# A change to a kernel

A Trainium2 kernel in Tile. Each change is traced through the code before it is run; then its result is given, and at the end why.

## The inputs

From the reference program:

~~~python
D_MODEL = 1024
BATCH = 1
SEQ = 2048
DEPTH = 1
D_MIX = D_MODEL
HEAD_DIM = 64
ATTN_WIDTH = D_MIX // 2
ATTN_HEADS = ATTN_WIDTH // HEAD_DIM
CONV_DIM = D_MIX - ATTN_WIDTH
CONV_GROUPS = 8
CONV_K = 3
D_FF = 2816
BLOCK_Q = 128
EPS = 1e-6
N_MOD = 6
IN_SPLITS = (ATTN_WIDTH, 2 * ATTN_WIDTH, 3 * ATTN_WIDTH, 3 * ATTN_WIDTH + ATTN_HEADS,
             3 * ATTN_WIDTH + ATTN_HEADS + CONV_DIM, 3 * ATTN_WIDTH + ATTN_HEADS + 2 * CONV_DIM)
D_IN = 3 * ATTN_WIDTH + ATTN_HEADS + 3 * CONV_DIM
kernel_name = "hymba_fox_shortconv_convffn_adaln"
_drawn_inputs = setup_inputs
def setup_inputs(seed: int = 0) -> dict:
    key = jax.random.key(seed)
    ks = jax.random.split(key, 16)
    f32 = jnp.float32
    nrm = lambda k, shape, std: jax.random.normal(k, shape, f32) * std
    return {
        "x": nrm(ks[0], (BATCH, SEQ, D_MODEL), 1.0),
        "c": nrm(ks[1], (BATCH, D_MODEL), 1.0),
        "w_ada": nrm(ks[2], (DEPTH, D_MODEL, N_MOD * D_MODEL), 0.5 * D_MODEL ** -0.5),
        "b_ada": nrm(ks[3], (DEPTH, N_MOD * D_MODEL), 0.02),
        "norm1_g": 1.0 + nrm(ks[4], (DEPTH, D_MODEL), 0.02),
        "w_in": nrm(ks[5], (DEPTH, D_MODEL, D_IN), D_MODEL ** -0.5),
        "b_forget": jax.random.uniform(ks[6], (DEPTH, ATTN_HEADS), f32, 1.0, 4.0),
        "q_norm_g": 1.0 + nrm(ks[7], (DEPTH, HEAD_DIM), 0.02),
        "k_norm_g": 1.0 + nrm(ks[8], (DEPTH, HEAD_DIM), 0.02),
        "conv_mix_w": nrm(ks[9], (DEPTH, CONV_K, CONV_DIM), CONV_K ** -0.5),
        "w_out": nrm(ks[10], (DEPTH, D_MIX, D_MODEL), D_MIX ** -0.5),
        "norm2_g": 1.0 + nrm(ks[11], (DEPTH, D_MODEL), 0.02),
        "w_up": nrm(ks[12], (DEPTH, D_MODEL, 2 * D_FF), D_MODEL ** -0.5),
        "ffn_conv_w": nrm(ks[13], (DEPTH, CONV_K, 2 * D_FF), CONV_K ** -0.5),
        "w_down": nrm(ks[14], (DEPTH, D_FF, D_MODEL), D_FF ** -0.5),
    }
def setup_inputs(seed=0):
    import zlib
    import numpy as np
    out = dict(_drawn_inputs(seed))
    spreads = {}
    factors = {'norm1_g': 6.038,
     'q_norm_g': 200.0,
     'k_norm_g': 200.0,
     'norm2_g': 63.172,
     'b_forget': 57.136}
    for name, (base, spread) in spreads.items():
        noise = np.random.default_rng([zlib.crc32(name.encode()), seed]).standard_normal(out[name].shape)
        drawn = base * np.exp(spread * noise) if base else spread * noise
        out[name] = __import__('jax').numpy.asarray(drawn.astype(out[name].dtype))
    for name, factor in factors.items():
        out[name] = (out[name] * factor).astype(out[name].dtype)
    return out
~~~

## The kernel

This version passes the check below. Parts that the changes do not touch are left out, as marked.

~~~python
from contextlib import ExitStack
from itertools import chain
import concourse.bass as bass
import concourse.tile as tile
from concourse import mybir
from concourse.masks import make_identity
from concourse._compat import with_exitstack
F32 = mybir.dt.float32
F32R = mybir.dt.float32r
F16 = mybir.dt.float16
BF16 = mybir.dt.bfloat16
I32 = mybir.dt.int32
AF = mybir.ActivationFunctionType
ALU = mybir.AluOpType
AX = mybir.AxisListType
PSUM = bass.MemoryType.PSUM
DRAM = bass.MemoryType.DRAM
P = 128
S = 2048
D = 1024
H = 8
DH = 64
AW = 512
CD = 512
DFF = 2816
# ... lines 26 to 31 stand in the diff
WU = (NT + 1) * P
WB = 9
LEAD = 1
GROUP = 2
MID = 7
HS = 1.0
LINES = 528
NTEMP = 7
@with_exitstack
def kernel_body(
    ctx: ExitStack,
    tc: tile.TileContext,
    x: bass.AP,
    c: bass.AP,
    w_ada: bass.AP,
    b_ada: bass.AP,
    norm1_g: bass.AP,
    w_in: bass.AP,
# ... lines 50 to 57 left out
    w_down: bass.AP,
    out: bass.AP,
):
    nc = tc.nc
    V, A, G, T = nc.vector, nc.scalar, nc.gpsimd, nc.tensor
    x, c, out = x[0], c[0:1], out[0]
    w_ada, b_ada, w_in, w_out, w_up, w_down = w_ada[0], b_ada[0:1], w_in[0], w_out[0], w_up[0], w_down[0]
    b_forget, ffn_conv_w, conv_mix_w = b_forget[0:1], ffn_conv_w[0], conv_mix_w[0]
    const = ctx.enter_context(tc.tile_pool(name="const", bufs=1))
    edge = ctx.enter_context(tc.tile_pool(name="edge", bufs=1, side="right"))
    edge.tile([P, 120], F32, name="edge")
    dram = ctx.enter_context(tc.tile_pool(name="dram", bufs=1, space=DRAM))
    q_hi = dram.tile([P, 4, S], F16, name="q_hi")
    q_lo = dram.tile([P, 4, S], F16, name="q_lo")
    k_hi = dram.tile([P, 4, S], F16, name="k_hi")
    k_lo = dram.tile([P, 4, S], F16, name="k_lo")
    v_sc = dram.tile([S, AW], F32, name="v_sc")
    v16_sc = dram.tile([4, S, 2, P], F16, name="v16_sc")
    nf_sc = dram.tile([H, S], F32, name="nf_sc")
# ... lines 77 to 83 stand in the diff
    V.tensor_copy(ident_b, ident)
    ones = const.tile([P, P], F32, name="ones")
    V.memset(ones, 1.0)
    maskb = const.tile([P, P], BF16, name="maskb")
    V.memset(maskb, 0.0)
    G.affine_select(out=maskb, in_=maskb, pattern=[[-1, P]], compare_op=ALU.is_ge, fill=NEG, base=0, channel_multiplier=1)
    cst = const.tile([P, P], F32, name="cst")
    g2n = const.tile([P, KD], F32, name="g2n")
    fcw = const.tile([P, 132], F32, name="fcw")
    a1 = const.tile([P, KD], F32, name="a1")
    sh1 = const.tile([P, KD], F32, name="sh1")
    a2 = const.tile([P, KD], F32, name="a2")
    sh2 = const.tile([P, KD], F32, name="sh2")
    cact = const.tile([P, KD], F32, name="cact")
    gq = const.tile([P, 2], F32, name="gq")
    qk = cst[:, 96:102]
    rg = cst[:, 104:112]
    gates = const.tile([P, 2 * D], F32, name="gates")
    halo = const.tile([P, 2 * NPAIR, 2], F32, name="halo")
    G.memset(halo, 0.0)
# ... lines 104 to 108 left out
    def rsqrt_steps(pool, v, n, tag):
# ... lines 110 to 112 left out
        yield V.tensor_scalar(b, v.bitcast(I32), 1, None, op0=ALU.logical_shift_right)
        yield V.tensor_scalar(y.bitcast(I32), b, -1.0, 1597463007.0, op0=ALU.mult, op1=ALU.add)
        yield V.tensor_scalar(v, v, -0.5, None, op0=ALU.mult)
        for it in range(3):
            yield V.tensor_tensor(t, y, y, op=ALU.mult)
            yield V.tensor_tensor(t, t, v, op=ALU.mult)
            yield V.scalar_tensor_tensor(v if it == 2 else y, t, 1.5, y, op0=ALU.add, op1=ALU.mult)
    def rsqrt(*args):
        for _ in rsqrt_steps(*args):
            pass
    def pool_copy(dst, src):
        G.tensor_scalar(dst, src, 1.0, 0.0, op0=ALU.mult, op1=ALU.add)
    K = tc.keep_in_program_order
    def mm3(acc, ah, al, bh, bl, first, last, pin=True):
        for a, b, st, sp in ((ah, bh, first, False), (ah, bl, False, False), (al, bh, False, last)):
            ins = T.matmul(acc, lhsT=a, rhs=b, start=st, stop=sp)
            if pin:
                K(ins)
    st = ExitStack()
    end = ctx.enter_context(ExitStack())
    with ExitStack() as ph:
        hap = tc.tile_pool(name="ha", bufs=1, side="right")
        ha = hap.__enter__()
        wpool = ph.enter_context(tc.tile_pool(name="wpool", bufs=8))
        ps_t = ph.enter_context(tc.tile_pool(name="ps_t", bufs=2, space=PSUM))
        ps_m = ph.enter_context(tc.tile_pool(name="ps_m", bufs=6, space=PSUM))
        h_hi = [[None] * 4 for _ in range(KD)]
        h_lo = [[None] * 4 for _ in range(KD)]
        def alloc_h(pool, chunks):
            for k in range(KD):
                for i in chunks:
                    h_hi[k][i] = pool.tile([P, 512], F32R, name=f"hh{k}_{i}")
                    h_lo[k][i] = pool.tile([P, 512], F32R, name=f"hl{k}_{i}")
        alloc_h(ha, (0, 1))
        def w_slice(src, shape):
            raw = wpool.tile(shape, F32, tag="wr", name="wr", bufs=4)
            nc.sync.dma_start(raw, src)
            return w_split(raw, shape)
        def w_split(raw, shape, eng=V):
            hi, lo = [
                wpool.tile([P, LINES], F32R, tag=t, name=t)[:, 0 : AW + H] if shape[1] == AW + H else wpool.tile(shape, F32R, tag=t, name=t)
                for t in ("wh", "wl")
            ]
            A.activation(hi, raw, AF.Copy)
            eng.tensor_tensor(lo, raw, hi.bitcast(F32), op=ALU.subtract)
            return hi, lo
        with ExitStack() as pa:
            ap = pa.enter_context(tc.tile_pool(name="ap", bufs=1, side="right"))
# ... lines 161 to 167 left out
            rows = lambda v: v.rearrange("a (r k) -> (a r) k", k=P)
            nc.sync.dma_start(sm[64:72, :], rows(c))
            nc.sync.dma_start(sm[0:48, :], rows(b_ada))
            nc.sync.dma_start(sm[48:56, :], rows(norm1_g))
            x_t = []
            def load_x(ch):
                for i in range(4 * ch, 4 * ch + 4):
                    x_t.append((wap_pool if ch == 1 else ap).tile([P, D], F32, tag="x", name="x_t", bufs=4))
# ... lines 176 to 178 left out
            T.transpose(pt[:, 0:P], sm, ident)
# ... lines 180 to 182 left out
            A.activation(ce, cc, AF.Exp, scale=-1.0)
            V.tensor_scalar(ce, ce, 1.0, None, op0=ALU.add)
# ... lines 185 to 187 left out
            V.scalar_tensor_tensor(bg, cst[:, KD : 2 * KD], 1.0, cst[:, 48:56], op0=ALU.add, op1=ALU.mult)
            wv = []
            def modulation(j, other=()):
                other = iter(other)
                pmod = ps_t.tile([P, 512], F32, tag="tr", name="pmod")
                wa = wap_pool.tile([P, KD, 2 * P], F32, tag="wa", name="wa")
                for s in range(2):
                    nc.sync.dma_start(
                        wa[:, :, s * P : (s + 1) * P],
                        w_ada[:, s * D + j * P : s * D + (j + 1) * P].rearrange("(k p) n -> p k n", p=P),
                    )
                raw = wap_pool.tile([P, LINES], F32, tag="wvr", name="wvr", bufs=4)[:, 0 : AW + H]
                nc.sync.dma_start(raw, w_in[j * P : (j + 1) * P, 2 * AW : 3 * AW + H])
                acc = [wap_pool.tile([P, 2 * P], F32, tag=f"mo{e}", name="acc", bufs=2) for e in range(2)]
                for k in range(KD):
                    a = acc[k % 2]
                    if k < 2:
                        K(V.tensor_scalar(a, wa[:, k, :], cact[:, k : k + 1], None, op0=ALU.mult))
                    else:
                        K(V.scalar_tensor_tensor(a, wa[:, k, :], cact[:, k : k + 1], a, op0=ALU.mult, op1=ALU.add))
                    for _ in range(2):
                        for ins in other:
                            K(ins)
                            break
                for ins in other:
                    K(ins)
                for s in range(2):
                    for e in range(2):
                        K(T.matmul(
                            pmod[:, s : s + 1], lhsT=acc[e][:, s * P : (s + 1) * P], rhs=ones[:, 0:1], start=e == 0, stop=e == 1
                        ))
                K(A.activation(sh1[:, j : j + 1], pmod[:, 0:1], AF.Identity, bias=cst[:, j : j + 1]))
                K(A.activation(
# ... lines 221 to 223 left out
                wv.append(w_split(raw, [P, AW + H]))
            def normalize(ch):
                ss = ap.tile([P, 16], F32, tag="ss", name="ss", bufs=2)[:, 0:4]
                for t in range(4):
                    i = ch * 4 + t
                    junk = ap.tile([P, D], BF16, tag="junk", name="junk")
                    K(A.activation(junk, x_t[i], AF.Square, accum_out=ss[:, t : t + 1]))
                yield V.tensor_scalar(ss, ss, 1.0 / D, EPS, op0=ALU.mult, op1=ALU.add)
                yield from rsqrt_steps(ap, ss, 4, "r")
                for t in range(4):
                    i = ch * 4 + t
                    if ch < 1 and t % 2:
                        G.tensor_scalar(x_t[i], x_t[i], ss[:, t : t + 1], 0.0, op0=ALU.mult, op1=ALU.add)
                    else:
                        K(V.tensor_scalar(x_t[i], x_t[i], ss[:, t : t + 1], None, op0=ALU.mult))
            def transpose_in(ch, k):
                pt = ps_t.tile([P, 512], F32, tag="tr", name="pt")
                for t in range(4):
                    K(T.transpose(pt[:, t * P : (t + 1) * P], x_t[ch * 4 + t][:, k * P : (k + 1) * P], ident))
                hf32 = ap.tile([P, 512], F32, tag="hf", name="hf32", bufs=2)
                K(A.activation(hf32, pt, AF.Identity, bias=sh1[:, k : k + 1], scale=a1[:, k : k + 1]))
                if ch:
                    pool_copy(h_hi[k][ch], hf32)
                else:
                    K(A.activation(h_hi[k][ch], hf32, AF.Copy))
                rest = lambda: K(V.tensor_tensor(h_lo[k][ch], hf32, h_hi[k][ch].bitcast(F32), op=ALU.subtract))
# ... lines 250 to 252 left out
            def value_products(pv, ch, t, k):
                ah, al = h_hi[k][ch][:, t * P : (t + 1) * P], h_lo[k][ch][:, t * P : (t + 1) * P]
                for n in range(2):
                    bh, bl = wv[k][0][:, n * 260 : (n + 1) * 260], wv[k][1][:, n * 260 : (n + 1) * 260]
                    mm3(pv[n][:, 0:260], ah, al, bh, bl, k == 0, k == KD - 1)
# ... lines 258 to 260 left out
            early = [[ps_m.tile([P, 512], F32, tag="mm", name="pv") for _ in range(2)] for _ in range(3)]
            for k in range(KD + 2):
# ... lines 263 to 268 left out
                if k == KD - 1:
# ... lines 270 to 272 left out
                    next(norms)
# ... lines 274 to 278 left out
            nc.sync.dma_start(sm3[56:64, :], rows(norm2_g))
            nc.sync.dma_start(sm3[72:84, :], rows(conv_mix_w))
            for i, g in enumerate((q_norm_g, k_norm_g)):
                for j in range(2):
                    nc.sync.dma_start(sm3[84 + i : 85 + i, j * DH : (j + 1) * DH], g)
            fr = rows(ffn_conv_w)
            nc.sync.dma_start(sm2, fr[0:P, :])
            nc.sync.dma_start(sm3[86:90, :], fr[P:132, :])
            for ch in range(4):
# ... lines 288 to 290 left out
                if ch == 2:
                    load_x(3)
                    for g, col in ((0, 2 * D), (1, 5 * D)):
                        nc.sync.dma_start(gates[:, g * D : (g + 1) * D], b_ada[0, col : col + D].partition_broadcast(P))
                for t in range(4):
# ... lines 296 to 300 left out
                    else:
                        pv = [ps_m.tile([P, 512], F32, tag="mm", name="pv") for _ in range(2)]
                        for k in range(KD):
                            value_products(pv, ch, t, k)
                            first = {3: 1, 6: 2, 11: 3}
                            if i in first and k >= 4:
                                transpose_in(first[i], k - 4)
                            elif i - 1 in first and k < 4:
                                transpose_in(first[i - 1], k + 4)
                            elif (i, k) == (4, 4):
# ... lines 311 to 315 left out
                    K(A.activation(vt[:, 0:260], pv[0][:, 0:260], AF.Copy))
# ... lines 317 to 329 left out
        bp = ph.enter_context(tc.tile_pool(name="bp", bufs=2))
# ... lines 331 to 336 left out
        V.tensor_tensor(e_, e_, f2, op=ALU.max)
        A.activation(e_, e_, AF.Exp, scale=-1.0)
        V.tensor_scalar(s_, e_, 2.0, None, op0=ALU.add)
        V.reciprocal(s_, s_)
        V.tensor_tensor(s_, s_, e_, op=ALU.mult)
        V.tensor_tensor(e_, s_, s_, op=ALU.mult)
# ... lines 343 to 345 left out
        V.scalar_tensor_tensor(p_, p_, 1.0, s_, op0=ALU.add, op1=ALU.mult)
        V.tensor_scalar(e_, f2, 0.0, None, op0=ALU.min)
        V.scalar_tensor_tensor(f2, p_, -2.0, e_, op0=ALU.mult, op1=ALU.add)
        tri = bp.tile(n, F32, tag="p_", name="tri", bufs=1)
        G.affine_select(out=tri, in_=ones, pattern=[[1, P]], compare_op=ALU.is_ge, fill=0.0, base=0, channel_multiplier=-1)
# ... lines 351 to 431 left out
        def project(w, col, gain, dst_hi, dst_lo, hooks, lull, following):
# ... lines 433 to 447 left out
            for i in range(NT):
                ch, t = divmod(i, 4)
                acc = ps_m.tile([P, 512], F32, tag="mm", name="acc")
# ... lines 451 to 488 left out
        def modulate(m):
            col, q = ((3, 0), (4, 1), (2, 2), (5, 3))[m // 4][0] * D, m % 4
            acc = bp.tile([P, 256], F32, tag="mo", name="mo", bufs=2)
# ... lines 492 to 512 left out
            def rows():
# ... lines 514 to 569 left out
        def load_head(h):
            pr, r0 = h // 2, (h % 2) * DH
            r1 = r0 + DH
            tiles, steps = [], []
# ... lines 574 to 584 left out
        for j in range(4):
# ... lines 586 to 589 left out
            for ch in range(4):
                if j == 3 and ch == 2:
                    hap.__exit__(None, None, None)
                    sp = st.enter_context(tc.tile_pool(name="sp", bufs=2, side="right"))
                    head, steps = load_head(0)
# ... lines 595 to 597 left out
                for name in ("x", "c", "b"):
                    pr[name] = ps_m.tile([P, 512], F32, tag="mm", name="pr")
                    for k in range(KD):
                        wh, wl = w[name][k // 4]
# ... lines 602 to 630 left out
    fb = end.enter_context(tc.tile_pool(name="fb", bufs=1))
    rim = fb.tile([P, 32], F32, name="rim")
    sums, om, osc, oinv = rim[:, 0:16], rim[:, 16:18], rim[:, 18:20], rim[:, 20:21]
    def raw_tile():
        return fq.tile([P, 1024], F32, tag="raw", name="raw", bufs=4)
    def pair_tiles():
        return (
            fq.tile([P, 1024], F32R, tag="hi", name="hi", bufs=4),
            fq.tile([P, 1024], F32R, tag="lo", name="lo", bufs=4),
# ... lines 640 to 643 left out
    wo, kept, src, wp, mp = {}, {}, {}, {}, {}
    def load_out(n):
        hf, k = n // 8, order[n % 8]
        n0 = hf * 512
        wo[k, hf] = t = fb.tile([P, 512], F32, tag=f"wo{k}{hf}", name="wo")
        K(nc.sync.dma_start(t, w_out[k * P : (k + 1) * P, n0 : n0 + 512]))
        if n == 0:
            wo["junk"] = fb.tile([P, 1024], BF16, tag="src7", name="junk")
# ... lines 652 to 661 left out
        pt = pool.tile([P, 512], F32, tag="x", name="pt")
# ... lines 663 to 666 left out
        pt = pool.tile([P, 512], F32, tag="x", name="pt")
# ... lines 668 to 670 left out
        K(V.tensor_scalar(bits, bits, 0x7F800000, None, op0=ALU.bitwise_and))
        K(V.reciprocal(osc, osc))
        K(V.tensor_scalar(bits, bits, 0x7F800000, None, op0=ALU.bitwise_and))
        K(V.tensor_scalar(osc, osc, 16384.0, None, op0=ALU.mult))
# ... lines 675 to 677 left out
    def load_mixed(Q, i):
        k, cols = order[i], slice(Q * 512, (Q + 1) * 512)
        src[Q, k] = fb.tile([P, 512], F32, tag=f"src{i}", name="src")
        K(nc.sync.dma_start(src[Q, k], m_at[k][:, cols] if k < 4 else m_cv[k - 4][:, cols]))
    def scaled_pair(tile, raw, scale):
        hi, lo = tile[:, 0:512], tile[:, 512:1024]
        K(A.activation(hi, raw, AF.Copy, scale=scale))
        K(V.scalar_tensor_tensor(lo, raw, scale, hi, op0=ALU.mult, op1=ALU.subtract))
        return hi, lo
    def prepare(Q, hf, i):
        k = order[i]
        if Q == 0:
            if i % 2 == 0:
                wp["two"] = fq.tile([P, 2048], F16, tag=("hi", "lo")[hf], name="wp", bufs=4)
            n0 = i % 2 * 1024
            wp[k, hf] = scaled_pair(wp["two"][:, n0 : n0 + 1024], wo[k, hf], osc[:, 1:2])
        if hf == 0:
            mp[Q, k] = scaled_pair(fb.tile([P, 1024], F16, tag=f"wo{k}{Q % 2}", name="mp"), src[Q, k], osc[:, 0:1])
            if Q < 3:
                load_mixed(Q + 1, i)
    def mixed():
        todo = [(Q, hf, i) for Q in range(4) for hf in range(2) for i in range(8)]
        prepare(*todo[0])
        ready = 1
        yield
        for n, (Q, hf, i) in enumerate(todo):
            n0, k = hf * 512, order[i]
            rows = [slice((Q * 4 + t) * P, (Q * 4 + t + 1) * P) for t in range(4)]
            while ready < min(n + (3 if n < 14 else 5), 64):
                prepare(*todo[ready])
                ready += 1
            if hf == 0 and i == 2:
                if Q < 3:
                    kept[Q] = [wide_temp()[:, 0:D] if Q == 1 else raw_tile() for _ in range(4)]
                    for xp, r in zip(kept[Q], rows):
                        K(nc.sync.dma_start(xp, x[r, :]))
            if Q == 3 and i == 2:
                kept[3] = [fb.tile([P, 512], F32, tag=f"src{4 * hf + t}", name="x_q") for t in range(4)]
                for xp, r in zip(kept[3], rows):
                    K(nc.sync.dma_start(xp, x[r, n0 : n0 + 512]))
            if i == 0:
                acc = [ps_d.tile([P, 512], F32, tag="d", name="acc") for _ in range(4)]
            if i != 6:
                for t in range(4):
                    for e in (i,) if i < 7 else (6, 7):
                        a, b = [m[:, t * P : (t + 1) * P] for m in mp[Q, order[e]]]
                        mm3(acc[t], a, b, *wp[order[e], hf], e == 0, e == 7)
            if i == 7:
                for t in range(4):
                    xp = kept[Q][t][:, n0 : n0 + 512] if Q < 3 else kept[Q][t]
                    K(V.scalar_tensor_tensor(xp, acc[t], oinv, xp, op0=ALU.mult, op1=ALU.add))
                    if Q == 3:
                        G.dma_start(x1_sc[Q * 4 + t][:, n0 : n0 + 512], xp)
                    elif hf:
                        G.dma_start(x1_sc[Q * 4 + t], kept[Q][t])
            yield
    with ExitStack() as ph:
        cs = ph.enter_context(tc.tile_pool(name="cs", bufs=6))
        cp = ph.enter_context(tc.tile_pool(name="cp", bufs=2))
        ps_s = st.enter_context(tc.tile_pool(name="ps_s", bufs=4, space=PSUM, side="right"))
# ... lines 738 to 748 left out
        for h in range(H):
            for u in range(NT // 2):
                rows = [], []
                for p, i in enumerate((NT - 1 - u, u)):
                    w = (i + 1) * P
                    for c0 in range(0, w, 512):
                        rows[p].append((h, u, p, i, c0, min(w - c0, 512), c0 + 512 >= w))
                for n in range(4):
                    chunks += [r[n] for r in rows if n < len(r)]
        products = []
        def product(g):
            if len(products) > g:
                return
            while len(products) < min(g + GROUP, len(chunks)):
                h, u, _, i, c0, cw, last = chunks[len(products)]
# ... lines 764 to 766 left out
                K(T.matmul(ps[:, 0:cw], lhsT=qt, rhs=kh[:, c0 : c0 + cw], start=True, stop=False))
                K(T.matmul(ps[:, 0:cw], lhsT=qt, rhs=kl[:, c0 : c0 + cw], start=False, stop=not last))
                if last:
                    K(T.matmul(ps[:, cw - P : cw], lhsT=ident_b, rhs=maskb, start=False, stop=True))
                products.append(ps)
        taken[0] = 0
        def scores(un):
# ... lines 774 to 779 left out
            while taken[0] < len(chunks) and chunks[taken[0]][:2] == (un["h"], un["u"]):
                _, _, p, i, c0, cw, last = chunks[taken[0]]
# ... lines 782 to 787 left out
                K(V.tensor_tensor_reduce(
                    out=s_t[:, o0 + c0 : o0 + c0 + cw], in0=ps[:, 0:cw], in1=nf[:, c0 : c0 + cw], scale=1.0,
                    scalar=-3.0e38 if g == 0 else mx[:, p, g - 1 : g],
                    op0=ALU.add, op1=ALU.max, accum_out=mx[:, p, g : g + 1],
                ))
                if last:
# ... lines 794 to 796 left out
        def weights(un):
            s_t = un["s"]
            nb = cs.tile([P, 2], F32, tag="nb", name="nb")
            K(A.activation(nb, un["mx"], AF.Copy, scale=qk[:, 5:6], bias=LN_PS))
            for p, (_, n, b0) in enumerate(un["parts"]):
                cols = s_t[:, b0 * P : (b0 + n) * P]
                K(A.activation(cols, cols, AF.Exp, bias=nb[:, p : p + 1], scale=qk[:, 4:5], accum_out=un["l"][:, p : p + 1]))
                yield
            un["wide"] = wide = cp.tile([P, 2, WU - WB * P], F16, tag="wide", name="wide", bufs=3)
        def turn(un):
# ... lines 807 to 811 left out
            K(G.tensor_scalar(wide[:, 0, :], s_t[:, WB * P : WU], 1.0, 0.0, op0=ALU.mult, op1=ALU.add))
            K(G.tensor_tensor(wide[:, 1, :], s_t[:, WB * P : WU], wide[:, 0, :], op=ALU.subtract))
            nc.sync.dma_start_transpose(far.rearrange("p a b n -> p (a b) n"), wide.rearrange("p a n -> p (a n)"))
            late = []
            def blocks(b0):
                nb = min(4, WB - b0)
                pt = ps_x.tile([P, 512], F32, tag="x", name="pt")
                for b in range(nb):
                    K(T.transpose(pt[:, b * P : (b + 1) * P], s_t[:, (b0 + b) * P : (b0 + b + 1) * P], ident))
                th, tl = [near[:, a, b0 : b0 + nb, :].rearrange("p b n -> p (b n)") for a in range(2)]
                K(A.activation(th, pt[:, 0 : nb * P], AF.Copy))
                late.append((tl, pt[:, 0 : nb * P], th))
            def rest():
                tl, pt, th = late.pop(0)
                K(V.tensor_tensor(tl, pt, th, op=ALU.subtract))
# ... lines 827 to 839 left out
        def values(un):
            near, far = un["t"]
            h = un["h"]
            rings.append(rings.pop(0))
            po2 = rings[0]
            for p, (i, n, b0) in enumerate(un["parts"]):
                po = po2[:, p, :]
                for b in range(n):
# ... lines 848 to 851 left out
                    K(T.matmul(po, lhsT=t[:, 0, :], rhs=vh, start=b == 0, stop=False))
                    K(T.matmul(po, lhsT=t[:, 0, :], rhs=vl, start=False, stop=False))
                    K(T.matmul(po, lhsT=t[:, 1, :], rhs=vh, start=False, stop=b == n - 1))
# ... lines 855 to 860 left out
        def store(at, pr, chs):
            for ch in chs:
                pt = ps_x.tile([P, 512], F32, tag="x", name="pt")
                for t in range(4):
                    K(T.transpose(pt[:, t * P : (t + 1) * P], at[:, ch * 4 + t, :], ident))
                if pr < 3:
                    tm = fb.tile([P, 512], F32, tag=f"src{ch}", name="tm")
                else:
                    tm = cp.tile([P, 1024], F32, tag="wide", name="tm", bufs=3)[:, 0:512]
                K(A.activation(tm, pt, AF.Copy, scale=vi))
# ... lines 871 to 876 left out
        for s in range(H * nu + 8):
            h, u = divmod(s, nu)
            run = []
            if h < H:
                if u == 0:
                    steps = []
                    if h + 1 < H:
                        heads[h + 1], steps = load_head(h + 1)
                    if h % 2 == 0:
                        if h:
                            v16.append(load_values(h // 2))
                        at = cp.tile([P, NT, P], F32, tag="at", name="at")
                elif h + 1 < H:
                    steps[u - 1]()
                units.append({"h": h, "u": u, "at": at})
            for back, stage in ((1, weights), (0, scores), (2, turn), (4, values)):
                if 0 <= s - back < H * nu:
                    run.append(stage(units[s - back]))
            if s >= 16 and s % 16 in (0, 4):
                slow.append(store(units[s - 5]["at"], (s - 16) // 16, (0, 3) if s % 16 == 0 else (1, 2)))
            if s % 2 == 0 and 28 <= s < 60:
                gated.append(load_out((s - 28) // 2))
            if (H - 1) * nu <= s < H * nu - 1:
                load_mixed(0, s - (H - 1) * nu)
            if s == 61:
                slow.append(out_scales(ps_x))
            if s == H * nu:
                st.close()
                fq = end.enter_context(tc.tile_pool(name="fq", bufs=2, side="right"))
                ps_d = end.enter_context(tc.tile_pool(name="ps_d", bufs=4, space=PSUM, side="right"))
            if s == H * nu:
                mix = mixed()
                next(mix)
            n = 0
            while run or n < 3:
                run = [g for g in run if next(g, 1) is None]
                n += 1
                if n == 3:
                    slow = [g for g in slow if next(g, 1) is None]
            if 28 <= s < 60 and s % 2:
                gated[-1][0]()
            if 30 <= s <= 60 and s % 2 == 0:
                gated[(s - 30) // 2][1]()
            if s == H * nu:
                load_mixed(0, 7)
            if s >= H * nu:
                next(mix)
        for g in slow:
            for _ in g:
                pass
    with ExitStack() as ph:
        fp = ph.enter_context(tc.tile_pool(name="fp", bufs=1))
        ps_u = ph.enter_context(tc.tile_pool(name="ps_u", bufs=3, space=PSUM))
        ps_n = ph.enter_context(tc.tile_pool(name="ps_n", bufs=1, space=PSUM))
        def temp():
# ... lines 932 to 942 stand in the diff
        def low(raw, hi, lo):
            K(V.tensor_tensor(lo, raw, hi, op=ALU.subtract))
        def pair(name, k):
            both = fp.tile([P, 1024], F16, tag=f"{name}{k}", name=name)
            bt[name, k] = both[:, 0:512], both[:, 512:1024]
# ... lines 948 to 955 stand in the diff
            K(A.activation(h, pt, AF.Identity, bias=sh2[:, k : k + 1], scale=a2[:, k : k + 1]))
            return h
        def norm2(Q):
            if Q == 0:
                fp.tile([P, 96], F32, name="rim2")
            ss = fp.tile([P, 16], F32, tag="ss", name="ss", bufs=2)[:, 0:4]
            xn[Q] = kept[Q] if Q < 2 else [wide_temp()[:, 0:D] for _ in range(4)]
            if Q >= 2:
                for t in range(4):
                    K(nc.sync.dma_start(xn[Q][t], x1_sc[Q * 4 + t]))
                yield
            for t in range(4):
                junk = fp.tile([P, D], BF16, tag="t2", name="junk", bufs=NTEMP)
                K(A.activation(junk, xn[Q][t], AF.Square, accum_out=ss[:, t : t + 1]))
                if t % 2:
                    yield
            K(V.tensor_scalar(ss, ss, 1.0 / D, EPS, op0=ALU.mult, op1=ALU.add))
            for ins in rsqrt_steps(fp, ss, 4, "r"):
                K(ins)
# ... lines 975 to 981 stand in the diff
                        h = columns(Q, 4 * n + k)
# ... lines 983 to 994 stand in the diff
                high(b2, b22[0])
                diff(t3, b2, b1)
                diff(b1, b1, b11[0])
                low(b2, *b22)
                yield
                diff(b1, b1, b11[1])
                high(b1, t1s[0])
                high(t3, t3s[0])
                diff(b2, b2, b1)
                low(b1, *t1s)
                low(t3, *t3s)
                high(b2, t2s[0])
                yield
                diff(t4, b21[1], b2)
# ... lines 1009 to 1015 stand in the diff
        add = lambda o, a, b: K(V.tensor_tensor(o, a, b, op=ALU.add))
        sub = lambda o, a, b: K(V.tensor_tensor(o, a, b, op=ALU.subtract))
        used = [0]
        def up_pair():
            n, j = divmod(used[0], 4)
            used[0] += 1
            return [fb.tile([P, 1024], F16, tag=f"wo{order[2 * j + e]}{n % 2}", name="pair") for e in range(2)]
        def up_weights(i):
            raws = [raw_tile() if i else fp.tile([P, 1024], F32, tag="first", name="raw", bufs=2) for _ in range(2)]
            for raw, ct in zip(raws, (i, NPAIR + i)):
                nc.sync.dma_start(
                    raw.rearrange("p (k n) -> p k n", n=P), w_up[:, ct * P : (ct + 1) * P].rearrange("(k p) n -> p k n", p=P)
                )
            (a11, a12), (a21, a22) = [[raw[:, 0:512], raw[:, 512:1024]] for raw in raws]
            pa, pb, pc, pd = [up_pair() for _ in range(4)]
            for raw in raws[::-1]:
                K(A.activation(raw, raw, AF.Copy, scale=rg[:, 1:2]))
            ops = [*halves(pa), *halves(pb), *halves(pc), halves(pd)[0]]
            s1 = temp()
            yield ops
            add(s1, a21, a22)
            sub(a21, a11, a21)
            yield
            high(raws[0], pa[0])
            yield
            low(raws[0], *pa)
            sub(a11, s1, a11)
            sub(a12, a12, a11)
            high(s1, ops[6][0])
            low(s1, *ops[6])
            yield
            high(raws[0], pb[0])
            yield
            low(raws[0], *pb)
            yield
            high(raws[1], pc[0])
            yield
            low(raws[1], *pc)
            yield
        ready = {}
        def first_weights():
            wts = up_weights(0)
            ready["ops"] = next(wts)
            ready["wts"] = wts
# ... lines 1060 to 1070 stand in the diff
            K(A.activation(hi, raw, AF.Copy))
            K(V.tensor_tensor(lo, raw, hi.bitcast(F32), op=ALU.subtract))
            y, wd = halves((hi, lo))
# ... lines 1074 to 1087 stand in the diff
                for k in range(4):
                    c = slice(k * P, (k + 1) * P)
                    bh, bl = bt[name, k]
                    for a, b, st, sp in (
                        (ah[:, c], bh, first and k == 0, False), (ah[:, c], bl, False, False), (al[:, c], bh, False, k == 3)
                    ):
                        K(T.matmul(acc, lhsT=a, rhs=b, start=st, stop=sp, skip_group_check=True))
            def keep_halo(u, ct):
                if hv == 0:
                    K(A.activation(halo[:, ct, :], u[:, 1024:1026], AF.Copy))
            def tap(u, ct):
                y = wide_temp()[:, 0:1024]
                K(A.activation(y, u[:, 0:1024], AF.Copy, scale=fcw[:, ct : ct + 1]))
                return y
            def taps(y, u, ct):
                for m in (1, 2):
                    K(V.scalar_tensor_tensor(y, u[:, m : m + 1024], fcw[:, m * 44 + ct : m * 44 + ct + 1], y, op0=ALU.mult, op1=ALU.add))
            def finish(i, p1, Y, gate, val, yg):
                taps(yg, gate, i)
                add(val[:, 2:514], p1, Y)
                yield
                yv = tap(val, NPAIR + i)
                keep_halo(val, NPAIR + i)
# ... lines 1111 to 1123 stand in the diff
                ]
                next(wts)
                if last:
                    next(last)
                next(wts)
                product(X, o11, "b11", True)
                wts = up_weights(i + 1) if i + 1 < NPAIR else first_pairs(hv)
                ops = next(wts)
                p1 = temp()
# ... lines 1133 to 1138 stand in the diff
                product(Y, os2, "t2", True)
                u2 = temp()
                add(u2, p1, Y)
                next(wts)
                if last:
                    next(last)
                product(X, o12, "b21", False)
                K(A.activation(gate[:, 2:514], X, AF.Copy))
                next(wts)
                next(wts)
                product(Z, os1, "t1", True)
                p5 = temp()
                K(A.activation(p5, Z, AF.Copy))
                product(Y, os3, "t3", False)
                u3 = temp()
                add(u3, p1, Y)
                add(val[:, 514:1026], u3, p5)
                product(Z, os4, "b22", False)
                next(wts)
                add(gate[:, 514:1026], u2, Z)
                yg = tap(gate, i)
                keep_halo(gate, i)
                next(wts)
# ... lines 1162 to 1173 stand in the diff
                        loaded += 1
                    pairs[todo[split]] = split_pair(raws.pop(todo[split]))
                    split += 1
# ... lines 1177 to 1200 stand in the diff
        early = chain(steps[0], (None for _ in range(1)), steps[1], weights)
        for n, _ in enumerate(mix, 8):
            if n >= 17 and n % 8 != 7:
                next(early, None)
        for _ in early:
# ... lines 1206 to 1212 stand in the diff
def kernel(**inputs):
    import numpy as _np
    import concourse.bacc as _bacc
    import concourse.tile as _tile
    from concourse import mybir as _mybir
    from concourse.bass_utils import run_bass_kernel_spmd as _run
    nc = _bacc.Bacc("TRN2", target_bir_lowering=False, num_devices=1)
    arrays, args = {}, []
    for name in _INS:
        a = _np.ascontiguousarray(inputs[name])
        arrays[f"in_{name}_dram"] = a
        args.append(nc.dram_tensor(f"in_{name}_dram", a.shape, _mybir.dt.from_np(a.dtype), kind="ExternalInput").ap())
    for i, (shape, dtype) in enumerate(_OUTS):
        dt = _mybir.dt.from_np(_np.dtype(dtype))
        args.append(nc.dram_tensor(f"out_{i}_dram", shape, dt, kind="ExternalOutput").ap())
    with _tile.TileContext(nc) as tc:
        kernel_body(tc, *args)
    r = _run(nc, [arrays], core_ids=[0])
    return r.results[0]["out_0_dram"]
~~~

## The check

Each version is built for the chip and then run in the instruction-level simulator with its race detector on. The run must end, and the outputs must be finite and agree with the reference within bounds. A version can fail by a data race, a semaphore race, a deadlock, NaN or inf, wrong values, a read of memory that it has not written, or a refusal by the build. The simulator fills memory that was never written with NaN and refuses most reads of bytes that still belong to an earlier tile. Tile gives a tile its slot at its first write; tiles of one tag take their slots in the order in which the code first writes them, while other ready work may be reordered; a deadlock over slots is found when the kernel is built. The race detector takes semaphore waits and drains, with what follows from them, as order. Queue order serves between TensorE's matmuls and transposes, except in the row-tile case below; on another engine it does not order a compute instruction's write after an earlier compute instruction's read, whatever the distance. It also counts as data races, when nothing orders them, two engines on one PSUM bank and 32-partition quadrant, reads included; two matmuls from different row tiles of one tiling mode into one bank and quadrant; and two Pool instructions in which different Q7 cores both read or both write the same 16 partitions, the cores being counted from each operand's start partition. A wait on an engine's compute instruction covers its earlier compute instructions. Most reads of SBUF or PSUM bytes last written under another tensor's name are refused, padding included.

## Change 1, to the kernel above

~~~diff
--- before.py
+++ after.py
@@ -26,6 +26,7 @@
 NT = S // P
 KD = D // P
 NPAIR = DFF // P
+NJ = NPAIR // 2
 EPS = 1e-6
 NEG = -1.0e38
 LN_PS = 9.704060527839234
@@ -77,7 +78,8 @@
     m_at = [dram.tile([P, S], F32, name=f"m_at{i}") for i in range(4)]
     m_cv = [dram.tile([P, S], F32, name=f"m_cv{i}") for i in range(4)]
     x1_sc = [dram.tile([P, D], F32, name=f"x1_sc{i}") for i in range(NT)]
-    y_sc = [dram.tile([P, S], F32, name=f"y_sc{i}") for i in range(NPAIR)]
+    y_op = {n: [dram.tile([P, D], F32, name=f"y_{n}_{j}") for j in range(NJ)] for n in ("b11", "b21", "b22", "t1", "t2", "t3", "t4")}
+    w_op = {n: [dram.tile([P, D], F32, name=f"w_{n}_{j}") for j in range(NJ)] for n in ("a11s3", "a12a22", "s1s2", "s4")}
     ident = const.tile([P, P], F32, name="ident")
     make_identity(nc, ident)
     ident_b = const.tile([P, P], BF16, name="ident_b")
@@ -932,11 +934,6 @@
             return fp.tile([P, 512], F32, tag="t2", name="t2", bufs=NTEMP)
         def wide_temp():
             return fp.tile([P, 1040], F32, tag="w4", name="w4", bufs=5)[:, 0:1026]
-        def add_gated(acc, gate, src, dst):
-            g = temp()
-            K(V.tensor_tensor(g, acc, gate, op=ALU.mult))
-            K(V.tensor_tensor(src, src, g, op=ALU.add))
-            nc.sync.dma_start(dst, src)
         bt = {}
         def high(raw, hi):
             K(A.activation(hi, raw, AF.Copy))
@@ -948,8 +945,9 @@
             return bt[name, k]
         diff = lambda o, a, b: K(V.tensor_tensor(o, a, b, op=ALU.subtract))
         xn = {}
+        spare = {"bank": lambda: ps_n.tile([P, 512], F32, tag="n", name="pt")}
         def columns(Q, k):
-            pt = ps_n.tile([P, 512], F32, tag="n", name="pt")
+            pt = spare["bank"]()
             for t in range(4):
                 K(T.transpose(pt[:, t * P : (t + 1) * P], xn[Q][t][:, k * P : (k + 1) * P], ident))
             h = temp()
@@ -975,7 +973,7 @@
             for t in range(4):
                 K(V.tensor_scalar(xn[Q][t], xn[Q][t], ss[:, t : t + 1], None, op0=ALU.mult))
                 if t % 2:
-                    yield
+                    yield "bank" if t == 3 else None
             for k in range(4):
                 if Q % 2 == 0:
                     for n, name in enumerate(("b11", "b21")):
@@ -983,12 +981,12 @@
                         hi, lo = pair(name, k)
                         high(h, hi)
                         low(h, hi, lo)
-                        yield
+                        yield None if (k, n) == (3, 1) else "bank"
                     continue
                 b1 = columns(Q, k)
                 if k:
                     low(t4, *t4s)
-                yield
+                yield "bank"
                 b2, t3, t4 = columns(Q, 4 + k), temp(), temp()
                 b22, t1s, t2s, t3s, t4s = [pair(name, k) for name in ("b22", "t1", "t2", "t3", "t4")]
                 b11, b21 = bt["b11", k], bt["b21", k]
@@ -1009,7 +1007,7 @@
                 low(b2, *t2s)
                 K(V.tensor_tensor(t4, t4, b21[0], op=ALU.add))
                 high(t4, t4s[0])
-                yield
+                yield "bank" if k < 3 else None
             if Q % 2:
                 low(t4, *t4s)
                 yield
@@ -1060,11 +1058,17 @@
             for _ in range(5):
                 next(wts)
                 yield
-        def load_pair(n, i):
-            Q, hf = divmod(n, 2)
+        plan = (("a11", "b11"), ("s2", "t2"), ("a12", "b21"), ("s3", "t3"), ("s1", "t1"), ("a22", "t4"), ("s4", "b22"))
+        place = {
+            "a11": ("a11s3", 0), "s3": ("a11s3", 1), "a12": ("a12a22", 0), "a22": ("a12a22", 1), "s1": ("s1s2", 0), "s2": ("s1s2", 1),
+            "s4": ("s4", 0),
+        }
+        def load_pair(hv, p, j):
+            w, y = plan[p]
+            n, e = place[w]
             raw = raw_tile()
-            K(nc.sync.dma_start(raw[:, 0:512], y_sc[i][:, Q * 512 : (Q + 1) * 512]))
-            K(nc.sync.dma_start(raw[:, 512:1024], w_down[i * P : (i + 1) * P, hf * 512 : (hf + 1) * 512]))
+            K(nc.sync.dma_start(raw[:, 0:512], y_op[y][j][:, hv * 512 : (hv + 1) * 512]))
+            K(nc.sync.dma_start(raw[:, 512:1024], w_op[n][j][:, e * 512 : (e + 1) * 512]))
             return raw
         def split_pair(raw):
             hi, lo = pair_tiles()
@@ -1074,14 +1078,64 @@
             return (*y, *wd)
         raws, pairs = {}, {}
         def first_pairs(hv):
-            for i in range(3):
-                raws[4 * hv, i] = load_pair(4 * hv, i)
-            yield
-            for i in range(3):
-                pairs[4 * hv, i] = split_pair(raws.pop((4 * hv, i)))
+            for j in range(3):
+                raws[hv, 0, j] = load_pair(hv, 0, j)
+            yield
+            for j in range(3):
+                pairs[hv, 0, j] = split_pair(raws.pop((hv, 0, j)))
                 yield
             while True:
                 yield
+        stores = []
+        def store_later(dst, src):
+            stores.append(lambda: K(nc.sync.dma_start(dst, src)))
+        def flush():
+            while stores:
+                stores.pop(0)()
+        def gadd(o, a, b):
+            K(G.tensor_tensor(o, a, b, op=ALU.add))
+        def gsub(o, a, b):
+            K(G.tensor_tensor(o, a, b, op=ALU.subtract))
+        sums = {}
+        def down_inputs(i, hv, y):
+            j = i // 2
+            cols = slice(hv * 512, (hv + 1) * 512)
+            a, b = y[:, 0:512], y[:, 512:1024]
+            if i % 2 == 0:
+                t12 = fq.tile([P, 1024], F32, tag="lo", name="t12", bufs=4)
+                K(nc.sync.dma_start(y_op["b11"][j][:, cols], a))
+                gsub(t12[:, 0:512], b, a)
+                store_later(y_op["t1"][j][:, cols], t12[:, 0:512])
+                sums["t12"], sums["b"] = t12, b
+                return
+            t12, b12 = sums["t12"], sums["b"]
+            t34 = fq.tile([P, 1024], F32, tag="lo", name="t34", bufs=4)
+            K(nc.sync.dma_start(y_op["b21"][j][:, cols], a))
+            K(nc.sync.dma_start(y_op["b22"][j][:, cols], b))
+            gsub(t12[:, 512:1024], b, t12[:, 0:512])
+            gsub(t34[:, 0:512], b, b12)
+            gsub(t34[:, 512:1024], a, t12[:, 512:1024])
+            store_later(y_op["t2"][j][:, cols], t12[:, 512:1024])
+            store_later(y_op["t3"][j][:, cols], t34[:, 0:512])
+            store_later(y_op["t4"][j][:, cols], t34[:, 512:1024])
+        def down_weights(j):
+            wa, wb = [fp.tile([P, 1024], F32, tag="first", name="wd", bufs=2) for _ in range(2)]
+            for e, w in enumerate((wa, wb)):
+                K(nc.sync.dma_start(w, w_down[(2 * j + e) * P : (2 * j + e + 1) * P, :]))
+            yield
+            wc, wd = [fq.tile([P, 1024], F32, tag="lo", name="wd", bufs=4) for _ in range(2)]
+            a11, a21, a12, a22 = wa[:, 0:512], wa[:, 512:1024], wb[:, 0:512], wb[:, 512:1024]
+            s1, s2, s4 = wc[:, 0:512], wc[:, 512:1024], wd[:, 0:512]
+            for w in (wa, wb):
+                K(G.tensor_tensor(w, w, gates[:, D : 2 * D], op=ALU.mult))
+            gadd(s1, a21, a22)
+            gsub(a21, a11, a21)
+            gsub(s2, s1, a11)
+            gsub(s4, a12, s2)
+            for n, w in (("a11s3", wa), ("a12a22", wb), ("s1s2", wc)):
+                store_later(w_op[n][j], w)
+            store_later(w_op["s4"][j][:, 0:512], s4)
+            yield
         def up(hv):
             def product(acc, pair, name, first):
                 ah, al = pair
@@ -1111,13 +1165,17 @@
                 K(A.activation(yg, yg, AF.Silu))
                 taps(yv, val, NPAIR + i)
                 yield
-                K(V.tensor_tensor(yv, yg, yv, op=ALU.mult))
-                nc.sync.dma_start(y_sc[i][:, hv * 1024 : (hv + 1) * 1024], yv)
+                y = fq.tile([P, 1024], F32, tag="hi", name="y", bufs=4)
+                K(V.tensor_tensor(y, yg, yv, op=ALU.mult))
+                down_inputs(i, hv, y)
                 yield
             wts, ops = ready.pop("wts"), ready.pop("ops")
             last = None
             for i in range(NPAIR):
                 o11, o12, os2, os4, os3, o22, os1 = ops
+                flush()
+                if hv == 0 and i % 2:
+                    next(wsum)
                 X, Y, Z = [
                     (ps_u.tile([P, 512], F32, tag="u", name="acc") if i % 2 else ps_d.tile([P, 512], F32, tag="d", name="acc"))
                     for _ in range(3)
@@ -1133,6 +1191,9 @@
                 K(A.activation(p1, X, AF.Copy))
                 if last:
                     next(last)
+                if hv == 0 and i % 2 == 0:
+                    wsum = down_weights(i // 2)
+                    next(wsum)
                 gate, val = wide_temp(), wide_temp()
                 for u, ct in ((gate, i), (val, NPAIR + i)):
                     K(A.activation(u[:, 0:2], halo[:, ct, :], AF.Copy))
@@ -1162,12 +1223,45 @@
                 product(Y, o22, "t4", False)
                 last = finish(i, p1, Y, gate, val, yg)
             return last
-        def down(hv, side):
-            todo = [(n, i) for n in range(4 * hv, 4 * hv + 4) for i in range(NPAIR)]
+        def down(hv, side, other):
+            todo = [(hv, p, j) for p in range(7) for j in range(NJ)]
             loaded = split = 3
-            for e, (n, i) in enumerate(todo):
-                Q, n0 = n // 2, n % 2 * 512
-                rows = [slice((Q * 4 + t) * P, (Q * 4 + t + 1) * P) for t in range(4)]
+            rows = [[slice((Q * 4 + t) * P, (Q * 4 + t + 1) * P) for t in range(4)] for Q in (2 * hv, 2 * hv + 1)]
+            u2, u3 = [[fb.tile([P, 512], F32, tag=f"src{4 * n + t}", name="u") for t in range(4)] for n in range(2)]
+            bank = {
+                "d": lambda: ps_d.tile([P, 512], F32, tag="d", name="pt"),
+                "n": lambda: ps_n.tile([P, 512], F32, tag="n", name="pt"),
+            }
+            xs = {}
+            def x1_tiles(c, n):
+                xs[c, n] = [fb.tile([P, 512], F32, tag=f"wo{4 * c + t}1", name="xs") for t in range(4)]
+                for xp, r in zip(xs[c, n], rows[c]):
+                    K(nc.sync.dma_start(xp, x1_sc[r.start // P][:, n * 512 : (n + 1) * 512]))
+            def write(c, n, t, src):
+                K(nc.sync.dma_start(out[rows[c][t], n * 512 : (n + 1) * 512], src))
+            def evict(p, t):
+                a = acc[t]
+                if p == 0:
+                    K(A.activation(u2[t], a, AF.Copy))
+                elif p == 1:
+                    add(u2[t], u2[t], a)
+                elif p == 2:
+                    add(xs[0, 0][t], xs[0, 0][t], a)
+                    write(0, 0, t, xs[0, 0][t])
+                elif p == 3:
+                    add(u3[t], u2[t], a)
+                    gadd(u3[t], u3[t], xs[1, 1][t])
+                elif p == 4:
+                    add(u3[t], u3[t], a)
+                    write(1, 1, t, u3[t])
+                else:
+                    c, n = ((0, 1), (1, 0))[p - 5]
+                    add(xs[c, n][t], xs[c, n][t], a)
+                    write(c, n, t, xs[c, n][t])
+            flush()
+            extra = {(2, 2): (0, 0), (2, 6): (1, 1), (4, 3): (0, 1), (5, 2): (1, 0)}
+            sets, need = {}, None
+            for e, (_, p, j) in enumerate(todo):
                 while split < min(e + 3, len(todo)):
                     if loaded == split:
                         raws[todo[loaded]] = load_pair(*todo[loaded])
@@ -1177,24 +1271,41 @@
                 while loaded < min(e + 6, len(todo)):
                     raws[todo[loaded]] = load_pair(*todo[loaded])
                     loaded += 1
-                if i == 0:
-                    acc = [ps_d.tile([P, 512], F32, tag="d", name="acc") for _ in range(4)]
-                if i == NPAIR - 3:
-                    xs = [fb.tile([P, 512], F32, tag=f"src{n % 2 * 4 + t}", name="xs") for t in range(4)]
-                    for xp, r in zip(xs, rows):
-                        K(nc.sync.dma_start(xp, x1_sc[r.start // P][:, n0 : n0 + 512]))
-                if i != NPAIR - 2:
+                if (p, j) == (0, 4):
+                    flush()
+                if (p, j) in extra:
+                    x1_tiles(*extra[p, j])
+                if j == 6 and p in (4, 5):
+                    c, n = ((0, 1), (1, 0))[p - 4]
+                    for t in range(4):
+                        gadd(xs[c, n][t], xs[c, n][t], u2[t])
+                if j == 0:
+                    if p in (0, 4):
+                        sets["a"] = [ps_d.tile([P, 512], F32, tag="d", name="acc") for _ in range(4)]
+                    elif p in (1, 3):
+                        sets["b"] = [ps_u.tile([P, 512], F32, tag="u", name="acc") for _ in range(3)] + [bank["n"]()]
+                    acc = sets["b" if p in (1, 3, 5) else "a"]
+                if j != NJ - 2:
                     for t in range(4):
                         c = slice(t * P, (t + 1) * P)
-                        for j in (i,) if i < NPAIR - 1 else (i - 1, i):
-                            yh, yl, wh, wl = pairs[n, j]
-                            mm3(acc[t], yh[:, c], yl[:, c], wh, wl, j == 0, j == NPAIR - 1)
-                if e < 3 or e % 2 == 0:
-                    next(side, None)
-                if i == NPAIR - 1:
-                    for t in range(4):
-                        add_gated(acc[t], gates[:, D + n0 : D + n0 + 512], xs[t], out[rows[t], n0 : n0 + 512])
-            for _ in side:
+                        for jj in (j,) if j < NJ - 1 else (j - 1, j):
+                            yh, yl, wh, wl = pairs[hv, p, jj]
+                            for a, b, st, sp in (
+                                (yh, wh, jj == 0 and p in (0, 1, 3, 4), False), (yh, wl, False, False), (yl, wh, False, jj == NJ - 1)
+                            ):
+                                K(T.matmul(acc[t], lhsT=a[:, c], rhs=b, start=st, stop=sp, skip_group_check=True))
+                        if j == NJ - 1:
+                            evict(p, t)
+                window = p in (0, 2, 3, 6) and (p == 0 or j >= 2)
+                spare["bank"] = bank["d" if p == 3 else "n"]
+                for _ in range(2 if p == 2 and j >= 4 else 1):
+                    if need != "bank" or window:
+                        need = next(side, "end")
+                        if need == "end":
+                            next(other, None)
+                    else:
+                        next(other, None)
+            for _ in chain(side, other):
                 pass
         steps = {Q: norm2(Q) for Q in range(4)}
         weights = first_weights()
@@ -1206,7 +1317,7 @@
             pass
         for hv in range(2):
             last = up(hv)
-            down(hv, last if hv else chain(last, steps[2], steps[3], first_weights()))
+            down(hv, *((last, iter(())) if hv else (chain(last, steps[2], steps[3]), first_weights())))
 _INS = ["x", "c", "w_ada", "b_ada", "norm1_g", "w_in", "b_forget", "q_norm_g", "k_norm_g", "conv_mix_w", "w_out",
         "norm2_g", "w_up", "ffn_conv_w", "w_down"]
 _OUTS = [((1, 2048, 1024), "float32")]
~~~

### Trace

1. Hunks in order.
- `NJ` = 11.
- DRAM: `y_sc` goes; `y_op` (7×11) and `w_op` (4×11) come, each [128,1024].
- `add_gated` goes; `columns` takes its bank from `spare["bank"]`.
- `norm2` yields "bank" before resumptions that call `columns`.
- `load_pair`/`first_pairs` are re-indexed as (hv,p,j).
- New `store_later`/`flush`, `gadd`/`gsub`, `down_inputs`, `down_weights`: tags `hi`, `lo` (4 slots each) and `first` (2).
- `finish` writes `y` in tag `hi`; `up` gains `flush` and `wsum` calls.
- `down` is rewritten: seven products, PSUM sets a (`d`×4) and b (`u`×3 + `n`), tiles `src*` and `wo*1`.
- The last call passes `side` and `other`.

2. Algebra. Even `i` gives a=B11, b=B12; odd `i` gives a=B21, b=B22. Written values: t1=B12−B11, t2=B22−t1, t3=B22−B12, and `gsub(t34[:, 512:1024], a, t12[:, 512:1024])` = B21−t2, the negative of the usual T4. Weights: even rows carry A11|A21, odd rows A12|A22. The code forms s1=A21+A22, then overwrites A21 by s3=A11−A21 after s1 has read it, then s2=s1−A11, s4=A12−s2. The halves stored match `place`: s3 is half 1 of a11s3, a22 half 1 of a12a22, s2 half 1 of s1s2. The gate multiplies columns of w, which equals multiplying output columns.

3. Evictions.
- p0: u2=P1. p1: u2+=s2·t2.
- p2 uses set a with start False, so the bank holds P1+A12·B21: C11, tokens 0-511, columns 0-511, `write(0, 0, ...)`.
- p3 starts set b: u3=u2+P7, plus xs[1,1].
- p4 restarts set a with P5: u3+=P5, giving C22, `write(1, 1, ...)`.
- p5 goes on in set b: P7+A22·(B21−t2); xs[0,1] already has u2 from (4,6). That is C21 with the sign absorbed.
- p6 goes on in set a: P5+s4·B22, and xs[1,0] got u2 at (5,6). That is C12.

All four quadrants are right.

4. Accumulation after a read. p2 adds onto a bank ACT read at p0. The Trainium skill's PSUM page says last_mm leaves the bits set and that a synchronised read in mid-group is allowed. Only a start matmul or transpose in that bank would clear them. Set a is a live tile from p0 to p2, so no other tile has its banks; the same holds for set b from p3 to p5.

5. Can `columns` need a bank that is held? `window` admits p=0, and p=2, 3, 6 from j=2. In p=0 and p=2 the `n` bank is outside set b (not yet allocated, or evicted at the end of p1). In p=3 set b holds `n`, but `spare["bank"]` is `d`, and set a ended at p2. In p=6 set b ended at p5. Resumptions: after t=3 "bank"; Q=2 marks every step but the last; Q=3 marks before `columns(Q, k)`, before `columns(Q, 4 + k)`, and after each k<3. The yields between contain no `columns` call. The tail after the loop uses `n`, free by then. PSUM is 4+3+1 banks as before.

6. DRAM write before read. `finish` has three segments, and `up` calls `next(last)` three times an iteration, so `down_inputs(i-1)` runs in iteration i. For i=21 its segments run at e=0, 1, 2 of `down`; t2, t3, t4 of j=10 are queued there and emitted by the flush at (0,4). The first load of t2 j=10 is for e=21, issued no earlier than e=16. b11 j=10 is stored in iteration 21 and loaded at e=5. `down_weights(10)` finishes at i=21; its stores go out at `down`'s first flush, before a11 j=10 is loaded. The unwritten half of `w_op["s4"]` is never read, since e=0. The order of DMA after DMA comes from Tile's tracked dependencies.

7. Slots of `lo`, steady state. First writes: wc0, wd0, t12_0 (i=1), t34_0 (i=2), wc1, wd1, t12_1 (i=3), t34_1 (i=4). wc1 needs wc0's store, flushed at i=2. t12_1 needs t2 of j=0, flushed at i=3. t34_1 needs t34_0's stores, also i=3. Every release is emitted ahead of the reuse.

8. Slots of `lo` at i=21, the suspicious place. Its flush frees t12_9 and t34_9; wc10 and wd10 hold two slots. Then come lo of pair 0, t12_10, lo of pairs 1 and 2. The last two need wc10's and wd10's slots, whose stores are emitted only by the flush at the head of `down`, later in the code. Is that a cycle? The blocked write is on VectorE. The stores are on the sync queue and depend on Pool results from the start of i=21. The sync DMAs ahead of them (b11 of i=20, first raw loads) depend on VectorE work ahead of the blocked write. No sync instruction between waits for it. The store is thus ready work that can be scheduled past the blocked write, provided `keep_in_program_order` orders per engine; its body is not printed.

9. Next trips. e=2: lo of pair 4 waits for the matmuls of e=1; t34_10 for those of e=2, emitted earlier. e=3: lo of pair 5 finds t12_10, t34_10, pairs 3 and 4; pair 3 is released by matmuls of e=3, which need only pair 3. e=4: pair 6 likewise waits for e=4's matmuls. At e=10 pairs 9 to 12 fill exactly four slots. Tag `hi` follows: y20 goes once t34_10 has read b12, and y21 takes pair 2's slot.

10. Other tags. `first`: wa_{j+1} loads in iteration 2j+2 after that iteration's flush stored wa_j; the first weights of hv=1 follow `down`'s flush. `wo*1`: set n=21 is parity 1 and ends with `up`; n=22 is parity 0, so xs does not overlap live weights. xs[0,1] at (4,3) follows xs[0,0]'s write at p2's end; xs[1,0] at (5,2) follows xs[1,1]'s use at p3. u2 and u3 occupy eight `src` tags, whose earlier contents are finished. No tag grows.

11. Legality. All Pool operands that the change adds are SBUF tiles starting at partition 0, so in them each Q7 core stays on its own 16 partitions; the accumulators are read only by ACT and VectorE, which respects the skill's PSUM rule that GpSimd has no access. `sums = {}` rebinds the name of the `rim` slice; hidden closures may have used it, but `mixed` and `prepare` as printed use only `osc` and `oinv`, and the scale work is drained before.

12. Precision: both operands keep hi/lo F32R pairs with three products, and one Winograd level adds only a small error growth.

13. Weighing: no certain fault was found. The riskiest access is lo of pairs 1 and 2 taking wc10's and wd10's slots ahead of the flush in code; it closes because the `stores.pop(0)()` DMAs depend on nothing behind the blocked write. A residual chance of a slot deadlock remains there. The forecast is a pass.

Verdict before the run: it passes the check (chance of passing: 70 in 100).

### Result

The version passed the check. It also gave the right result on a Trainium2 chip.

## Why change 1 passed

A near version deadlocked:

~~~text
DeadlockException: Deadlock detected!
Tile raw_18723 (needed by I-18725, InstDMACopy from kernel.py::1024) is waiting for a slot of tag 'first' of pool 'fp' (bufs=2); all of that tag's slots are held by wd_18118, wd_18119.
Tile lo_18317 (needed by I-18319, InstTensorTensor from kernel.py::1076) is waiting for a slot of tag 'lo' (without tag= or offset=, a tile's tag is its name) of pool 'fq' (bufs=4); all of that tag's slots are held by lo_18295, t12_18300, wd_18231, wd_18232.
[cut]
~~~

From that version to this one:

~~~diff
--- before.py
+++ after.py
@@ -1259,4 +1259,5 @@
                     add(xs[c, n][t], xs[c, n][t], a)
                     write(c, n, t, xs[c, n][t])
+            flush()
             extra = {(2, 2): (0, 0), (2, 6): (1, 1), (4, 3): (0, 1), (5, 2): (1, 0)}
             sets, need = {}, None
~~~

The tightest place is tag `lo` at the end of `up(0)`. After the last iteration's flush, `wc`, `wd`, the `lo` of pair 0 and `t12` fill the four slots, and the `lo` of pair 1 must take a slot from them. The stores that would free `wc` and `wd` are only lambdas in `stores` until a flush emits them.

`flush()` ahead of `down`'s loop emits them before any of the loop's raw loads. They need only Pool results already issued, so those slots come free.

The near version lacks only that line, and its next flush is at `(p, j) == (0, 4)`. The message shows a `lo` waiting while `lo_18295, t12_18300, wd_18231, wd_18232` hold all four slots.

From the code, the likely cycle runs through tag `raw`, also four slots. At e=0 the loop loads pairs 3, 4 and 5, and pair 5's raw tile needs pair 1's split. The weight stores stand behind that load under `K` on the sync queue. Pair 1's split waits for those stores.

The other entry agrees: `raw_18723` of tag `first` waits on `wd_18118, wd_18119`, likely `wa` and `wb`, whose stores are held back too.

The rule, a tile's slot is free only after its last access, read or write, is issued and done, comes from the code and the message.

The trace in hindsight. Step 8 decided it: it found the slots held by wc10, wd10, the `lo` of pair 0 and t12_10, the four that the near version's message lists, and closed on the flush at the head of `down`. It did not name what that flush must precede, the raw load of pair 5 at e=0, so it left the doubt open at step 13.

The result settles that doubt for the build, and the chip run confirms the signs of steps 2 and 3. Step 8 rested on an assumption about `keep_in_program_order`, whose body is not printed; steps 10 and 11 rested partly on left-out lines.

To carry over. When stores are deferred in a list, check that each flush is emitted before any load on the same ordered queue that needs, through other tags, a slot those stores free. Count every holder of the tag at the change from one phase to the next.
